# A change to a kernel

A Trainium2 kernel in raw Bass. Each change is traced through the code before it is run; then its result is given, and at the end why.

## The inputs

From the reference program:

~~~python
D_MODEL = 2048
BATCH = 1
SEQ = 512
DEPTH = 1
N_META = 16
MIX_WIDTH = D_MODEL
RWKV_WIDTH = MIX_WIDTH // 2
RWKV_HEAD_DIM = 64
RWKV_HEADS = RWKV_WIDTH // RWKV_HEAD_DIM
RWKV_LORA_W = 64
RWKV_LORA_A = 64
RWKV_SHIFT_COLS = 3 * RWKV_WIDTH + RWKV_LORA_W + RWKV_LORA_A
RWKV_COLS = RWKV_SHIFT_COLS + RWKV_WIDTH
DIFF_WIDTH = MIX_WIDTH - RWKV_WIDTH
DIFF_HEAD_DIM = 64
DIFF_V_DIM = 2 * DIFF_HEAD_DIM
DIFF_HEADS = DIFF_WIDTH // DIFF_V_DIM
DIFF_COLS = 4 * DIFF_WIDTH
IN_COLS = RWKV_COLS + DIFF_COLS
ROPE_THETA = 10000.0
Q_BLOCK = 128
NORM_EPS = 1e-6
GN_EPS = 64e-5
SUBLN_EPS = 1e-5
kernel_name = "hymba_rwkv7_diffattn_hybrid"
_drawn_inputs = setup_inputs
def setup_inputs(seed: int = 0) -> dict:
    key = jax.random.key(seed)
    ks = jax.random.split(key, 24)
    f32 = jnp.float32
    nrm = lambda k, shape, s: jax.random.normal(k, shape, f32) * s
    H, Dh = RWKV_HEADS, RWKV_HEAD_DIM
    return {
        "x": nrm(ks[0], (BATCH, SEQ, D_MODEL), 1.0),
        "meta_tokens": nrm(ks[1], (N_META, D_MODEL), 1.0),
        "pre_norm_w": 1.0 + nrm(ks[2], (DEPTH, D_MODEL), 0.05),
        "w_in": nrm(ks[3], (DEPTH, D_MODEL, IN_COLS), D_MODEL ** -0.5),
        "rwkv_mu": jax.random.uniform(ks[4], (DEPTH, RWKV_SHIFT_COLS), f32, 0.0, 1.0),
        "rwkv_w0": jax.random.uniform(ks[5], (DEPTH, RWKV_WIDTH), f32, -3.0, 1.0),
        "rwkv_w_up": nrm(ks[6], (DEPTH, RWKV_LORA_W, RWKV_WIDTH), 0.1),
        "rwkv_a0": nrm(ks[7], (DEPTH, RWKV_WIDTH), 0.1),
        "rwkv_a_up": nrm(ks[8], (DEPTH, RWKV_LORA_A, RWKV_WIDTH), 0.1),
        "rwkv_k_k": 0.85 + nrm(ks[9], (DEPTH, RWKV_WIDTH), 0.05),
        "rwkv_k_a": 1.0 + nrm(ks[10], (DEPTH, RWKV_WIDTH), 0.05),
        "rwkv_r_k": nrm(ks[11], (DEPTH, H, Dh), 0.1),
        "rwkv_gn_w": 1.0 + nrm(ks[12], (DEPTH, RWKV_WIDTH), 0.05),
        "rwkv_gn_b": nrm(ks[13], (DEPTH, RWKV_WIDTH), 0.01),
        "diff_lam_q1": nrm(ks[14], (DEPTH, DIFF_HEAD_DIM), 0.1),
        "diff_lam_k1": nrm(ks[15], (DEPTH, DIFF_HEAD_DIM), 0.1),
        "diff_lam_q2": nrm(ks[16], (DEPTH, DIFF_HEAD_DIM), 0.1),
        "diff_lam_k2": nrm(ks[17], (DEPTH, DIFF_HEAD_DIM), 0.1),
        "diff_subln_w": 1.0 + nrm(ks[18], (DEPTH, DIFF_V_DIM), 0.05),
        "w_out": nrm(ks[19], (DEPTH, MIX_WIDTH, D_MODEL), MIX_WIDTH ** -0.5),
        "post_norm_w": 1.0 + nrm(ks[20], (DEPTH, D_MODEL), 0.05),
    }
def setup_inputs(seed=0):
    import zlib
    import numpy as np
    out = dict(_drawn_inputs(seed))
    spreads = {}
    factors = {'rwkv_k_k': 200.0,
     'rwkv_gn_b': 35.274,
     'diff_lam_q1': 200.0,
     'diff_subln_w': 9.322,
     'rwkv_a0': 4.271,
     'rwkv_k_a': 3.654,
     'rwkv_gn_w': 3.952,
     'diff_lam_q2': 3.097}
    for name, (base, spread) in spreads.items():
        noise = np.random.default_rng([zlib.crc32(name.encode()), seed]).standard_normal(out[name].shape)
        drawn = base * np.exp(spread * noise) if base else spread * noise
        out[name] = __import__('jax').numpy.asarray(drawn.astype(out[name].dtype))
    for name, factor in factors.items():
        out[name] = (out[name] * factor).astype(out[name].dtype)
    return out
~~~

## The kernel

This version passes the check below. Parts that the changes do not touch are left out, as marked.

~~~python
import math
import numpy as np
import concourse.bass as bass
from concourse import mybir
from contextlib import ExitStack
F32 = mybir.dt.float32
F32R = mybir.dt.float32r
F16 = mybir.dt.float16
ALU = mybir.AluOpType
ACT = mybir.ActivationFunctionType
AX = mybir.AxisListType.X
P = 128
D = 2048
SEQ = 512
META = 16
L = SEQ + META
KT = D // P
RW = 1024
NP_ = RW // P
HD = 64
CH = 64
PAD = CH - META
TP = PAD + L
NC = TP // CH
TG = 5
TPX = TG * P
GC = 3
NG = NC // GC
SC = NC - 1
KEPT = SC - 1
V_PAIRS = ((0, 2), (4, 6), (7,))
NV = len(V_PAIRS)
UK = 4
UPT = KT // UK
RING = 4
AHEAD = 3
AHEAD_Y = 2
LORA_COL = 3 * RW
G_COL = LORA_COL + P
ATT_COL = G_COL + RW
TILE_COLS = {"rwkv": (RW, 2 * RW, 0, G_COL),
             "attn": (ATT_COL, ATT_COL + RW, ATT_COL + 2 * RW, ATT_COL + 3 * RW)}
FIRST = {"rwkv": (0, 0, META - 2, None), "attn": (None, 0, 0, None)}
N_TILES = 1 + 4 * 2 * NP_
EDGE = 248
FIRST_HALF = META + 2 * P
WARM, WARM_TURN, WARM_LO = 20, 5, 7
EPS, GN_EPS, SUB_EPS = 1e-6, 64e-5, 1e-5
LAM0 = 0.8 - 0.6 * math.exp(0.0)
C_DECAY = math.exp(-0.5)
NEG = -3.0e38
PC = {}
# ... lines 53 to 57 left out
N_PAR = _n
NORM_ORDER = (4, 0, 1, 2, 3)
FILL = 3
# ... lines 61 to 89 left out
LEVELS = 6
# ... lines 91 to 97 left out
def hybrid_layer(nc, x, meta_tokens, pre_norm_w, w_in, rwkv_mu, rwkv_w0, rwkv_w_up, rwkv_a0, rwkv_a_up,
# ... lines 99 to 101 left out
    with ctx:
        def sb(name, shape, dt=F32):
            return ctx.enter_context(nc.sbuf_tensor(name, shape, dt))
        def sem(name):
            return ctx.enter_context(nc.semaphore(name))
# ... lines 107 to 133 left out
        ARENA = 16192
        arena = sb("arena", [P, ARENA])
        taken = {}
        def carve(stage, name, n, dt=F32):
            at = taken.get(stage, 0)
            words = n if dt is F32 else n // 2
            taken[stage] = at + words
            assert taken[stage] <= ARENA, (stage, name, taken[stage])
            v = arena[:, at:at + words]
            return v if dt is F32 else v.bitcast(dt)
# ... lines 144 to 160 left out
        def several(count, name, n, dt=F32):
            return [carve("rwkv", f"{name}{b}", n, dt) for b in range(count)]
# ... lines 163 to 182 left out
        MW = META * D // P
# ... lines 184 to 221 left out
        def c32v(name):
            at, w = C32[name]
            return c32[:, at:at + w]
        def c16v(k):
            return c16[:, k * P:(k + 1) * P]
# ... lines 227 to 231 left out
        tiles = [ctx.enter_context(nc.psum_tensor(f"tile{b}", [P, 1024], F32)) for b in range(2)]
        ma = ctx.enter_context(nc.psum_tensor("ma", [P, 1024], F32))
        mb = ctx.enter_context(nc.psum_tensor("mb", [P, 1024], F32))
        S = {}
        def s(name):
            if name not in S:
                S[name] = sem(name)
            return S[name]
        arrived = [sem(f"arrived{b}") for b in range(RING)]
        block = ctx.enter_context(nc.Block())
        INV_AT, INV_SPAN, INV_STEPS = 0.6, 21.1, 15.19
        CHAIN_FROM, CHAIN_STEP = 4.7, 1.0
        TURN_AT, LEVEL_AT, LEVEL_STEP = 2.2, 3.2, 2.0
        LATE_AT, LATE_STEP = 0.85, 0.7
        GN_AT, GN_SPREAD, GN_TURN, GN_DVE = 18.5, 7.1, 9.25, (10.25, 12.2, 14.5)
        GATE_AT = 36
        ROPE_AT = (26, 39.5)
        LORA_LAG = 4
        SQ_AT = 26
        NORM_AT, LORA_AT, KK_AT = 34.49, 36.4, 39.4
        SCAN_AT, KK_DVE, E_AT = (38.55, 39.15), 40.8, 40.9
        B_AT, K_AT = 42.4, 45.3
        PADS_AT = (46.2, 48.1, 48.9, 50.3)
        AR_AT, RKP_AT, BONUS_AT, BONUS_DVE = (52.85, 55.0), 57.1, 58.37, 59.6
        MIDDLE_AT, LAST_AT = (3.1, 3.6), (24.1, 24.6)
        TILE_AT = {"rwkv": 16.1, "attn": 15.5, None: 15.5}
        LEVEL_1 = 1.6
        MASK_AFTER = (2, 3)
        LAST_COLS = [[slice(0, D)]] * 2 + [[slice(0, D // 2), slice(D // 2, D)]] * 2
        def inv_at(g, step):
            return INV_AT + INV_SPAN * g + INV_SPAN * step / INV_STEPS
        def level_at(g, l, step):
            return inv_at(g, LEVEL_AT + LEVEL_STEP * (l - 1) + step)
        def chain_at(g, step, late, work):
            if late and work == "attn":
                return LATE_AT + LATE_STEP * step
            return inv_at((g + 1) % NG, CHAIN_FROM + CHAIN_STEP * step)
        def chunk_home(i, ch, late=0):
            return ch + GC * ((i - late) % 2) if ch >= NC - GC else ch
        def w_end_of(i, late=0):
            return w_ends[(i - late) % 2]
        def groups_so_far(i, g, late=0):
            return i * NG + (g + 1 - NG * (1 + late))
        def chunks_so_far(i, ch, late=0):
            return (i - 1 - late) * NC + ch + 1
        def states_so_far(i, ch, late=0):
            return (i - 1 - late) * SC + ch + 1
        def kept_so_far(i, ch, late=0):
            return (i - 1 - late) * KEPT + ch
        def v_turn(g, l):
            return l - 2 if g == 0 and 2 <= l < 2 + NV else None
        def rwkv_work(i, work, gn, group_norm, inverse, chain):
            gens = []
            if gn:
                gens += [chain(i, NG - 1, 1, work, gn), group_norm(i, work)]
            if work == "rwkv":
                for g in range(NG):
                    if g < NG - 1:
                        gens.append(chain(i, g, 0, work, gn))
                    gens.append(inverse(i, g))
            return gens
        def lo_places():
            spots = [inv_at(g, step) for g in range(NG) for step in (2.75, 4.55, 6.55, 8.55, 10.55, 12.55)]
            chosen = []
            for k in range(16):
                later = [p for p in spots if p >= 4 * k + 1.8 and p not in chosen]
                chosen.append(min(later, key=lambda p: abs(p - (4 * k + 4.5))) if later else 4 * k + 2.4)
            return chosen
        def gn_home(work):
            return tiles[1] if work == "rwkv" else mb
        def gn_at(work):
            return GN_AT if work == "rwkv" else 8.5
        FIRST_ATTN = NP_ + 1
        def attn_stage_at(i):
            return {FIRST_ATTN: 12, FIRST_ATTN + 1: 12.4, FIRST_ATTN + 2: 4.8}.get(i, 0)
        def attn_at(i, qi):
            return {FIRST_ATTN: 22.4, FIRST_ATTN + 1: 14.8, FIRST_ATTN + 2: 8}.get(i, 6.5) + 13 * qi
        def turn_lag(gn, qi):
            return 3 if gn and qi == 0 else 0
        def carried(g):
            while g[1] is not None:
                yield g[1] - KT * UK
                g[1] = next(g[0], None)
        def mixed(i):
            return ymix[:, i, :]
        def y_hi_of(k):
            return hn_hi[:, k, 0:SEQ]
        def y_lo_of(k):
            return hn_lo[:, k, 0:SEQ]
        def y_split_at(k):
            return 60.4 + 1.6 * k if k < AHEAD_Y else max(4 * k - 5.5, -1) if k < KT - 1 else 200
        def column(table, at, i):
            return table[:, at + i:at + i + 1]
        def meta_of(v):
            return v.rearrange("p (k j) t -> p j k t", j=2)[:, :, :, 0:META]
        def turn_home(j):
            return (ma, mb)[j // 2 % 2][:, j % 2 * 512:j % 2 * 512 + 2 * P]
        def turned_tokens(j):
            return j % KT, slice(META, FIRST_HALF) if j < KT else slice(FIRST_HALF, L)
        def out_banks(n):
            a, b = (tiles[0], tiles[1]) if n % 2 == 0 else (ma, mb)
            return [a[:, 0:512], a[:, 512:1024], b[:, 0:512], b[:, 512:1024]]
        def squares(act, n):
            for t in range(4):
                if t < 3 or n == 3:
                    act.wait_ge(s("rows_done"), 3 * n + t + 1)
                else:
                    act.wait_ge(s("unit_used"), UPT * N_TILES + KT * (n + 1))
                if n + t:
                    act.wait_ge(s("out_sq"), 4 * n + t)
                nc.scalar.activation(sq_junk, out_banks(n)[t], ACT.Square,
                                     accum_out=sq_sum[:, 4 * t + n:4 * t + n + 1]).then_inc(s("out_sq"), 1)
        def upto(gens, place):
            while True:
                due = [g for g in gens if g[1] is not None and g[1] <= place]
                if not due:
                    return
                g = min(due, key=lambda g: g[1])
                g[1] = next(g[0], None)
        def begin(*gens):
            return [[g, next(g, None)] for g in gens]
        def unit_of(i, k):
            return i * 16 + (UPT + k)
        class Steps:
            def __init__(self, eng, name):
                self.eng, self.sm, self.n = eng, s(name), 0
            def __call__(self, ins):
                self.n += 1
                ins.then_inc(self.sm, 1)
                self.eng.wait_ge(self.sm, self.n)
            def quiet(self, ins):
                self.n += 1
                ins.then_inc(self.sm, 1)
            def clear(self):
                if self.n:
                    self.eng.wait_ge(self.sm, self.n)
                    self.eng.sem_clear(self.sm)
                self.n = 0
        ITER = ([("rwkv", None, False), ("rwkv", "rwkv", False)] + [("rwkv", "rwkv", True)] * (NP_ - 2)
                + [("attn", "rwkv", True), ("attn", "attn", True)] + [("attn", "attn", False)] * (NP_ - 2)
                + [(None, "attn", False)])
        def iterations(body):
            for i, (proj, work, gn) in enumerate(ITER):
                body(i, proj, work, gn)
        @block.sync
        def _(sp):
            xs = x[0].rearrange("(t p) d -> p t d", p=P)
            def load_x(t):
                sp.dma_start(xin[:, t, :], xs[:, t, :]).then_inc(s(f"x_in{t}"), 16)
# ... lines 381 to 384 left out
            def load_unit(slot, col, rows0):
                src = w_in[0, rows0:rows0 + UK * P, col].rearrange("(k p) c -> p k c", p=P)
                sp.dma_start(w_raw[:, slot, :].rearrange("p (k c) -> p k c", k=UK),
                             src).then_inc(arrived[slot], 16)
            def load_lora(h):
                load_unit(h, slice(LORA_COL, LORA_COL + P), h * UK * P)
# ... lines 391 to 401 left out
            def body(i, proj, work, gn):
                if proj is None:
                    return
                first = 0 if proj == "rwkv" else NP_
                for k in range(16):
                    if k == 9 and i == 9:
                        sp.wait_ge(s("s_taken"), NP_ * SC)
                        sp.wait_ge(s("y_done"), NP_ * NG)
                        sp.dma_start(cos_t, rope_dram[:, 0:L]).then_inc(s("rope_in"), 16)
                        sp.dma_start(sin_t, rope_dram[:, L:2 * L]).then_inc(s("rope_in"), 16)
                    lora_next = k == 7 and proj == "rwkv"
                    q, h = divmod(k, UPT)
                    at = i * P + (TILE_COLS[proj][q] - first * P)
                    col = slice(at, at + P)
                    sp.wait_ge(s("lo_done"), unit_of(i, k) - (RING - 1))
                    if lora_next and i == 0:
                        sp.wait_ge(s("zeroed"), 1)
                    elif lora_next:
                        sp.wait_ge(s("z_done"), i)
                        sp.wait_ge(s("a_done"), i)
# ... lines 422 to 427 left out
            def out_units(n, features=range(KT)):
                for k in features:
                    src = w_out[0, k * P:(k + 1) * P, n * SEQ:(n + 1) * SEQ]
                    sp.wait_ge(s("lo_done"), n * KT + (UPT * N_TILES + k - (RING - 1)))
                    sp.dma_start(w_raw[:, k % RING, :], src
                                 ).then_inc(arrived[k % RING], 16)
# ... lines 434 to 451 left out
        def _(pe):
# ... lines 453 to 466 left out
            def keep_clock(count):
                for _ in range(count):
                    mm(tiles[0][:, 512:512 + P], ident, ident, start=True, stop=True)
            def lora_part(j):
                part, k = divmod(j, KT)
                at, tok, n = ((512 - FIRST_HALF, 0, FIRST_HALF), (512, FIRST_HALF, L - FIRST_HALF))[part]
                h, c = divmod(k, UK)
                cols = slice(c * P, (c + 1) * P)
                pe.wait_ge(s("hn_lo_made"), j + 1)
                pe.wait_ge(s("lo_done"), h + 1)
                for n_, (w, t) in enumerate(((w_hi, hn_hi), (w_hi, hn_lo), (w_lo, hn_hi))):
                    last = mm(tiles[0][:, at:at + n], w[:, h, cols], t[:, k, tok:tok + n],
                              start=(k == 0 and n_ == 0), stop=(k == KT - 1 and n_ == 2))
                if part and c == UK - 1:
                    last.then_inc(s("unit_used"), 1)
# ... lines 482 to 565 left out
            def inv_pe(i, g):
# ... lines 567 to 572 left out
                def turned_x(l):
                    vg = v_turn(g, l)
                    if vg is not None:
                        pe.wait_ge(s("v_taken"), (i - 1) * NV + vg + 1)
                    for c in range(GC):
                        last = mm(bank(1, c), bl(x16, c), ident16, start=True, stop=True)
                    last.then_inc(s("xt_done"), 1)
# ... lines 580 to 598 left out
                for l in range(1, LEVELS):
# ... lines 600 to 619 left out
                    vg = v_turn(g, l)
                    if vg is not None:
                        for c, ch in enumerate(V_PAIRS[vg]):
                            last = mm(bank(1, c), xv[:, ch * CH:(ch + 2) * CH], c32v("centre"), start=True, stop=True)
# ... lines 624 to 640 left out
            def chain_pe(i, g, late, work, gn):
                b = g % 2
                n = groups_so_far(i, g, late)
                for c in range(GC):
# ... lines 645 to 653 left out
                    if ch > 0:
                        pe.wait_ge(s("s_taken"), states_so_far(i, ch - 1, late))
                        if g > 0 and c == 0:
                            pe.wait_ge(s("y_taken"), n - 1)
                    o = mb[:, 0:P]
# ... lines 659 to 675 left out
            def attn_stage_pe(i, gn):
                n = i - NP_
                at = attn_stage_at(i)
                yield at
                if gn:
                    pe.wait_ge(s("inv_taken"), NP_ * NG)
                else:
                    pe.wait_ge(s("o_made"), n - 1)
                pe.wait_ge(s("tile_freed"), i * 4)
                for m in range(4):
                    nc.tensor.transpose(ma[:, m * P:(m + 1) * P], xr[:, m * P:(m + 1) * P], ident)
                nc.tensor.transpose(ma[0:META, 512:512 + P], xr[:, 512:L], ident).then_inc(s("vt_turned"), 1)
            def attn_pe(i, gn):
                n = i - NP_
                for qi in range(4):
                    base = attn_at(i, qi)
                    c = n * 4 + (qi - 3)
                    width = META + (qi + 1) * P
                    yield base
                    if qi == 0:
                        if gn:
                            pe.wait_ge(s("y_made"), NP_)
                        pe.wait_ge(s("roped"), n * 2)
                        pe.wait_ge(s("vt_taken"), n * 2)
                    else:
                        pe.wait_ge(s("at_taken"), c - 1)
                        pe.wait_ge(s("o_taken"), c - 1)
                    spans = ((EDGE, 0, L // 2), (512, L // 2, L // 2)) if qi == 3 else ((0, 0, width),)
                    for at, key, w in spans:
                        for m, o in ((0, ma), (1, mb)):
                            rows = slice(m * HD, (m + 1) * HD)
                            last = mm(o[:, at:at + w], q_rot[rows, qi * P:(qi + 1) * P], kr[rows, key:key + w],
                                      start=True, stop=True)
                            if key + w == width:
                                last.then_inc(s("score_done"), 1)
                    yield base + 7 + turn_lag(gn, qi)
                    pe.wait_ge(s("combined"), c)
                    for m in range(qi + 1):
                        nc.tensor.transpose(ma[:, m * P:(m + 1) * P], prob[0][:, m * P:(m + 1) * P], ident)
                    m = qi + 1
                    nc.tensor.transpose(ma[0:META, 512:512 + P], prob[0][:, m * P:m * P + META],
                                        ident).then_inc(s("at_turned"), 1)
                    yield base + 10 + turn_lag(gn, qi)
                    pe.wait_ge(s("at_taken"), c)
                    o = mb[:, 0:P]
                    for m in range(qi + 1):
                        mm(o, attn_t[:, m * P:(m + 1) * P], vt[:, m * P:(m + 1) * P], start=(m == 0), stop=False)
                    m = qi + 1
                    mm(o, attn_t[:, 4 * P:5 * P], vt[:, m * P:(m + 1) * P], start=False,
                       stop=True).then_inc(s("pv_done"), 1)
                at = attn_at(i, 3)
                yield at + 14
                pe.wait_ge(s("o_scaled"), n)
                for m in range(4):
                    last = nc.tensor.transpose(ma[:, m * P:(m + 1) * P], o_sb[:, m * P:(m + 1) * P], ident)
                last.then_inc(s("o_turned"), 1)
            def out_rows(n, k, t):
                bank = out_banks(n)[t]
                y = slice(t * P, (t + 1) * P)
                mm(bank, y_hi_of(k)[:, y], w_hi[:, k % RING, :], start=(k == 0), stop=False)
                mm(bank, y_hi_of(k)[:, y], w_lo[:, k % RING, :], start=False, stop=False)
                return mm(bank, y_lo_of(k)[:, y], w_hi[:, k % RING, :], start=False, stop=(k == KT - 1))
            def out_feature(n, k, gens=(), rows=range(4)):
# ... lines 739 to 741 left out
                for t in rows:
# ... lines 743 to 745 left out
                    if t == rows[-1]:
                        last.then_inc(s("unit_used"), 1)
                    elif k == KT - 1:
                        last.then_inc(s("rows_done"), 1)
                    upto(gens, 4 * k + t)
            def fill(k):
                pe.wait_ge(s("o_taken"), NP_ * 4)
                pe.wait_ge(s("lo_done"), UPT * N_TILES + KT + k + 1)
                for t in (2, 3):
                    out_rows(1, k, t)
            def body(i, proj, work, gn):
# ... lines 757 to 759 left out
                if proj == "rwkv":
                    gens.append(stage_pe(i))
                gens = begin(*gens) + begin(*late)
                late.clear()
                if proj is None:
                    upto(gens, -1)
                    out_feature(0, 0, gens, rows=(2, 3, 0, 1))
# ... lines 767 to 774 left out
                for k in range(16):
                    q, h = divmod(k, UPT)
                    if proj is not None:
                        u = unit_of(i, k)
                        g = i * 4 + (q + 1)
                        if h == 0 and (i or q):
                            pe.wait_ge(s("tile_freed"), g - 1)
                            if work == "rwkv" and q == 0:
                                pe.wait_ge(s("bonus_taken"), i)
                            if work == "rwkv" and gn and q == 2:
                                pe.wait_ge(s("gn_scaled"), i - 1)
                            if proj == "rwkv" and q == 3:
                                pe.wait_ge(s("kk_made"), i + 1)
                        pe.wait_ge(s("lo_done"), u + 1)
                    for c in range(UK):
                        if proj is not None:
                            last = feature_tile(tiles[(q + 1) % 2], h, h, c, FIRST[proj][q],
                                                gens if work == "rwkv" else (), k * UK + c)
                            if c == UK - 1:
                                last.then_inc(s("unit_used"), 1)
                        upto(gens, k * UK + c)
                if i in (FIRST_ATTN, FIRST_ATTN + 1):
                    late.extend(carried(g) for g in gens if g[1] is not None)
                else:
                    upto(gens, 1000)
# ... lines 800 to 802 left out
            for n in range(1, 4):
                if n >= 2:
                    pe.wait_ge(s("out_taken"), 4 * (n - 1))
                for k in range(KT if n < 3 else KT - RING):
                    out_feature(n, k, rows=range(2 if n == 1 and k < FILL else 4))
            for t in range(4):
                for k in range(KT - RING, KT):
# ... lines 810 to 814 left out
        def _(act):
            A = nc.scalar.activation
            steps = Steps(act, "act_step")
            def split_hi(u, slot, turn):
                act.wait_ge(arrived[slot], turn * 16)
                if u >= RING:
                    act.wait_ge(s("unit_used"), u - (RING - 1))
                nc.scalar.copy(w_hi[:, slot, :], w_raw[:, slot, :]).then_inc(s("hi_done"), 1)
            def square_sum(t, n, cols=slice(0, D)):
                act.wait_ge(s(f"x_in{t}" if t < 4 else "meta_in"), 16)
                if n:
                    act.wait_ge(s("norm_sq"), n)
                v = xin[:, t, cols] if t < 4 else xm
                w = v.shape[-1]
                A(junk[:, 0:w], v, ACT.Square, accum_out=norm_s[:, t:t + 1]).then_inc(s("norm_sq"), 1)
# ... lines 830 to 845 left out
            for j in range(2 * KT):
# ... lines 847 to 850 left out
                if j == 1:
                    split_hi(1, 1, 1)
                elif j == 3:
                    square_sum(3, 4)
                elif j in (8, 11):
                    split_hi(j // 3, j // 3, 1)
                elif j == 12:
                    act.wait_ge(s("norm_pow"), 5)
                    v = xin[:, 3, D // 2:]
                    A(v, v, ACT.Copy, scale=norm_s[:, 13:14]).then_inc(s("x_second3"), 1)
                elif j - KT in (10, 14):
                    u = UPT + (j - KT - 10) // UK
                    split_hi(u, u % RING, 2)
# ... lines 864 to 873 left out
            def swap_halves(f):
                swap, src, w = ((q_swap, xk, SEQ), (k_swap, xv, L))[f]
                for rows in range(0, P, HD // 2):
                    other = rows ^ (HD // 2)
                    A(swap[rows:rows + HD // 2, 0:w], src[other:other + HD // 2, 0:w],
                      ACT.Copy).then_inc(s("swapped"), 1)
# ... lines 880 to 901 left out
            def sq_act(i, work):
                yield SQ_AT
                act.wait_ge(s("tile_freed"), i * 4 + 2)
                if work == "rwkv":
                    act.wait_ge(s("bonus_taken"), i)
                act.wait_ge(s("zeroed"), 1)
                A(rkp[:, 0:TP], xk[:], ACT.Square, scale=column(par, PC["k_k"], i)).then_inc(s("sq_made"), 1)
            def gn_act(i, work):
                n = i - 1
                yield gn_at(work) + 2.5
                act.wait_ge(s("y_taken"), n * NG)
                act.wait_ge(s("tile_freed"), i * 4 + 1)
                A(t512b, ysum, ACT.Square).then_inc(s("y_squared"), 1)
                yield gn_at(work) + (GN_SPREAD if work == "rwkv" else 6)
                act.wait_ge(s("gn_powed"), n)
                A(t512b.rearrange("p (m d) -> p m d", d=HD), gn_pow.unsqueeze(2).broadcast_to([P, 8, HD]),
                  ACT.Copy).then_inc(s("gn_spread"), 1)
# ... lines 919 to 963 left out
            def gate_act(i, gn):
                yield GATE_AT
                if gn:
                    act.wait_ge(s("y_made"), i - 1)
                act.wait_ge(s("tile_freed"), i * 4 + 1)
                A(gate2[:], gate[:], ACT.Copy).then_inc(s("gate_moved"), 1)
            def inv_act(i, g):
                b = g % 2
                n = groups_so_far(i, g)
                W, H = GC * P, GC * CH
# ... lines 974 to 991 left out
                def take_xt(l):
                    act.wait_ge(s("xt_done"), n * 5 + (l - 5))
                    for rows in halves:
                        last = A(g3(xt16)[rows, :, rows], g3(ma[:, 512:512 + W])[rows, :, rows], ACT.Copy)
                    last.then_inc(s("xt_taken"), 1)
                for l in range(1, LEVELS):
# ... lines 998 to 1003 left out
                    vg = v_turn(g, l)
                    if vg is not None:
                        yield level_at(g, l, 1.7)
                        act.wait_ge(s("v_turned"), (i - 1) * NV + vg + 1)
# ... lines 1008 to 1011 left out
                        for h in range(2 - n_pairs, 2):
                            homes = [chunk_home(i, ch + h) for ch in V_PAIRS[vg]]
                            cs = slice(homes[0], homes[-1] + 1, homes[-1] - homes[0] or 1)
                            A(suv[top, cs, bottom], m3[halves[h], :, bottom], ACT.Copy)
                            last = A(suv[bottom, cs, top], m3[halves[h], :, top], ACT.Copy)
# ... lines 1017 to 1019 left out
            def chain_act(i, g, late, work, gn):
# ... lines 1021 to 1038 left out
                act.wait_ge(s("y_done"), n)
                if g == 0 and i > 1:
                    act.wait_ge(s("gn_scaled"), i - 1)
                c0 = 1 if g == 0 else 0
# ... lines 1043 to 1047 left out
            def attn_act(i, gn):
# ... lines 1049 to 1062 left out
                    act.wait_ge(s("y_made"), NP_)
                else:
                    act.wait_ge(s("o_made"), n - 1)
                act.wait_ge(s("tile_freed"), i * 4 + 1)
                A(gate2[:], gate[:], ACT.Copy).then_inc(s("gate_moved"), 1)
                for qi in range(4):
                    base = attn_at(i, qi)
                    c = n * 4 + (qi - 3)
                    at = EDGE if qi == 3 else 0
                    width = META + (qi + 1) * P
                    for m, o in ((0, ma), (1, mb)):
                        yield base + 3 + m
                        act.wait_ge(s("neg_made"), c * 2 + (m - 1))
                        A(prob[m][:, 0:width], o[:, at:at + width], ACT.Exp, scale=HD ** -0.5,
                          bias=at_neg[:, m:m + 1], accum_out=at_sum[:, m:m + 1]).then_inc(s("exp_made"), 1)
                    yield base + 8 + turn_lag(gn, qi)
                    act.wait_ge(s("at_turned"), c)
                    w = (qi + 1) * P
                    steps.quiet(A(attn_t[:, 0:w], ma[:, 0:w], ACT.Copy))
                    A(attn_t[0:META, 512:512 + P], ma[0:META, 512:512 + P], ACT.Copy).then_inc(s("at_taken"), 1)
                    yield base + 11.5 + turn_lag(gn, qi)
                    act.wait_ge(s("o_taken"), c)
                    A(o_sq, o_sb[:, qi * P:(qi + 1) * P], ACT.Square,
                      accum_out=at_var[:, qi:qi + 1]).then_inc(s("o_squared"), 1)
            def weights_act(i):
                for k in range(KT):
                    yield k * UK + 0.8
                    if i or k:
                        split_hi(unit_of(i, k + AHEAD), (k + AHEAD) % RING, i * 4 + (2 + (k + AHEAD) // UPT))
            def split_y_act(features):
                for k in features:
                    yield y_split_at(k)
                    act.wait_ge(s("unit_used"), UPT * N_TILES - (UPT - 1 - k // UK))
                    act.wait_ge(s("y_made" if k < NP_ else "o_made"), k % NP_ + 1)
                    A(y_hi_of(k), ymix[:, k, :], ACT.Copy).then_inc(s("y_hi"), 1)
            def body(i, proj, work, gn):
                gens = rwkv_work(i, work, gn, gn_act, inv_act, chain_act)
                if work == "attn":
                    gens.append(attn_act(i, gn))
                if work == "rwkv":
                    gens.append(gate_act(i, gn))
                if proj == "rwkv":
                    gens += [sq_act(i, work), stage_act(i)]
                if proj is not None:
                    gens.append(tile_act(i, proj, work, gn))
                else:
                    gens.append(split_y_act(range(AHEAD_Y, KT)))
                if i == FIRST_ATTN + NP_ - 2:
                    gens.append(split_y_act(range(AHEAD_Y)))
                gens = begin(*gens) + begin(*late)
                late.clear()
                gens += begin(weights_act(i))
                if i in (FIRST_ATTN, FIRST_ATTN + 1):
                    upto(gens, KT * UK - 0.5)
                    late.extend(carried(g) for g in gens if g[1] is not None)
                else:
                    upto(gens, 1000)
# ... lines 1120 to 1131 left out
        def _(pool):
            T = nc.gpsimd.tensor_tensor
            def split_lo(u, slot):
                pool.wait_ge(s("hi_done"), u + 1)
                T(w_lo[:, slot, :], w_raw[:, slot, :], w_hi[:, slot, :].bitcast(F32),
                  ALU.subtract).then_inc(s("lo_done"), 1)
# ... lines 1138 to 1146 left out
            def powed(done, out_, in_, w, name, n):
                pool.wait_ge(s(done), n)
                T(out_[:, 0:w], in_[:, 0:w], power[:, 0:w], ALU.pow).then_inc(s(name), 1)
            def split_lo_behind(u, slot):
                pool.wait_ge(s("lo_done"), u)
                split_lo(u, slot)
            def norm_pool(i):
                yield NORM_AT - 1.5
                powed("n2_taken", kk_pow, kk_small, 2 * TG, "kk_powed", i + 1)
            def gn_pool(i, work):
                yield gn_at(work) + 5
                powed("var_taken", gn_pow, gn_small, 8, "gn_powed", i - 1)
            def weights_pool(i, proj, work, gn):
                for k in range(KT):
                    yield k * UK + 1.6
                    if work == "attn" and proj is not None and gn and k == 0:
                        split_lo_behind(unit_of(i, k + AHEAD), (k + AHEAD) % RING)
                    elif work != "rwkv":
                        split_lo(unit_of(i, k + AHEAD), (k + AHEAD) % RING)
            def attn_pool(i, gn):
                yield attn_at(i, 3) + 12.7
                powed("ovar_taken", at_pow, at_var, 4, "o_powed", i - NP_)
            def body(i, proj, work, gn):
                gens = []
                if proj == "rwkv":
                    gens.append(norm_pool(i))
                if gn:
                    gens.append(gn_pool(i, work))
                if work == "attn":
                    gens.append(attn_pool(i, gn))
                gens = begin(*gens) + begin(*late)
                late.clear()
                gens += begin(weights_pool(i, proj, work, gn))
                if i in (FIRST_ATTN, FIRST_ATTN + 1):
                    upto(gens, KT * UK - 0.5)
                    late.extend(carried(g) for g in gens if g[1] is not None)
                else:
                    upto(gens, 1000)
# ... lines 1185 to 1191 left out
        def _(dve):
            V = nc.vector
            steps = Steps(dve, "dve_step")
            TT, STT, TS = V.tensor_tensor, V.scalar_tensor_tensor, V.tensor_scalar
            def variance(t, total):
                TS(norm_s[:, 5 + t:6 + t], total, 1.0 / D, EPS, ALU.mult, ALU.add).then_inc(s("norm_var"), 1)
            def scaled(t, half):
                v = xin[:, t, half * (D // 2):(half + 1) * (D // 2)]
                TS(v, v, norm_s[:, 10 + t:11 + t], None, ALU.mult).then_inc(s(f"x_second{t}" if half else f"x_scaled{t}"), 1)
            def take_lo(j):
                k, tokens = turned_tokens(j)
                dve.wait_ge(s("hn_hi_made"), j + 1)
                STT(hn_lo[:, k, tokens], turn_home(j), par[:, PC["pre"] + k:PC["pre"] + k + 1],
                    hn_hi[:, k, tokens].bitcast(F32), ALU.mult, ALU.subtract).then_inc(s("hn_lo_made"), 1)
# ... lines 1206 to 1236 left out
            for j in range(2 * KT):
                take_lo(j)
                if j == 3:
                    dve.wait_ge(s("norm_sq"), 5)
                    variance(3, norm_s[:, 3:4])
                elif j in (5, 8, 10):
                    dve.wait_ge(s("norm_pow"), 5 if j == 10 else 4)
                    scaled(*{5: (2, 0), 8: (2, 1), 10: (3, 0)}[j])
                elif j == KT:
                    TS(om_mu[:], par[:, 0:25], -1.0, 1.0, ALU.mult, ALU.add)
                    TS(half_w0[:], par[:, PC["w0"]:PC["w0"] + 8], 0.5, None, ALU.mult)
# ... lines 1248 to 1276 left out
            def tile_dve(i, proj, work, gn):
                for q in range(3):
                    yield 20 if q == 0 and gn and work == "attn" else 16 * q + TILE_AT[work] + ((0.65, 0.65, 3.4)[q] if work == "rwkv" else 0.1)
                    o = tiles[(q + 1) % 2]
                    xt = (xk, xv, xr)[q]
                    if proj == "rwkv":
                        dve.wait_ge(s("x_based"), i * 3 + (q + 1))
                        skip = FIRST[proj][q]
                        STT(xt[:, PAD + 1 + skip:TP], o[:, EDGE + skip:EDGE + L - 1], column(par, (8, 16, 0)[q], i),
                            xt[:, PAD + 1 + skip:TP], ALU.mult, ALU.add).then_inc(s("tile_freed"), 1)
                    else:
                        dve.wait_ge(s("unit_used"), i * 16 + (8 + 4 * q))
                        if work == "rwkv" and q == 1:
                            dve.wait_ge(s("bonus_taken"), NP_)
                            dve.wait_ge(s("v_turned"), NP_ * NV)
                        elif work == "rwkv":
                            dve.wait_ge(s("pads_made"), (NP_ - 1) * NG + 1 if q == 0 else NP_ * NG)
                        else:
                            if q < 2:
                                dve.wait_ge(s("roped"), (i - NP_) * 2 + (q - 1))
                            else:
                                dve.wait_ge(s("vt_turned"), i - NP_)
                        n, at = (SEQ, 0) if FIRST[proj][q] is None else (L, EDGE)
                        V.tensor_copy(xt[:, 0:n], o[:, at:at + n]).then_inc(s("tile_freed"), 1)
                yield 63.6
                dve.wait_ge(s("gate_tanh"), i + 1)
                STT(gate[:], tanh_g[:], 1.0, tiles[0][:, 0:SEQ], ALU.add, ALU.mult).then_inc(s("tile_freed"), 1)
# ... lines 1304 to 1320 left out
            def by_chunk(v):
                return v[:, 0:TP].rearrange("p (c t) -> p c t", c=NC)
            def ar_pads(cs, h):
                rows = halves[h]
                STT(ar5[rows, cs, 0, h, :], by_chunk(kk)[rows, cs], -1.0, e0[rows, cs], ALU.mult, ALU.mult)
                ins = TT(ar5[rows, cs, 1, h, :], by_chunk(xr)[rows, cs], e1[rows, cs], ALU.mult)
                if h:
                    ins.then_inc(s("pads_made"), 1)
            def stage_dve(i):
                n = i + 1
                yield NORM_AT + 0.8
                dve.wait_ge(s("n2_done"), n)
                TS(kk_small, tiles[0][:, 0:2 * TG], 1e-24, None, ALU.max).then_inc(s("n2_taken"), 1)
                for part, at in enumerate(SCAN_AT):
                    yield at
                    dve.wait_ge(s("decay_made"), n)
                    cut = (slice(0, 5 * CH), slice(5 * CH, TP))[part]
                    V.tensor_tensor_scan(tmp[:, cut], inside[:, cut], tmp[:, cut], 0.0, ALU.mult,
                                         ALU.add).then_inc(s("cum_made"), 1)
                yield KK_DVE
                dve.wait_ge(s("kk_turned"), n)
                STT(kk, xk[:], column(par, PC["k_k"], i), tiles[0][:, 0:TP], ALU.mult, ALU.mult).then_inc(s("kk_made"), 1)
                yield B_AT
                dve.wait_ge(s("e_made"), n * 2)
                dve.wait_ge(s("a_made"), n)
                dve.wait_ge(s("kk_made"), n)
                STT(tmp[:, 0:TP], kp, 1.0, kk, ALU.add, ALU.mult).then_inc(s("b_made"), 1)
                yield K_AT
                dve.wait_ge(s("k_scaled"), n)
                TT(kp, kp, xk[:], ALU.mult).then_inc(s("k_made"), 1)
                yield PADS_AT[0]
                dve.wait_ge(s("k_made"), n)
                dve.wait_ge(s("b_made"), n)
                if i:
                    dve.wait_ge(s("bk_turned"), i * NG)
                for h, rows in enumerate(halves):
                    TT(bk[rows, :, halves[1 - h]], by_chunk(kp)[rows], by_chunk(emi)[rows], ALU.mult)
                    yield PADS_AT[h + 1]
                for h, rows in enumerate(halves):
                    STT(bk[rows, :, rows], by_chunk(tmp)[rows], 0.5, by_chunk(emi)[rows], ALU.mult, ALU.mult)
                    yield (PADS_AT[3], AR_AT[0])[h]
                dve.wait_ge(s("tile_freed"), i * 4 + 4)
                if i:
                    dve.wait_ge(s("u_done"), (i - 1) * NC + GC)
                for h in range(2):
                    ar_pads(slice(0, GC), h)
                    yield AR_AT[1]
                yield RKP_AT
                STT(rkp[:, 0:TP], xr[:], column(par, PC["r_k"], i), kp, ALU.mult,
                    ALU.mult).then_inc(s("rkp_made"), 1)
                yield BONUS_DVE
                dve.wait_ge(s("bonus_done"), n)
                TT(mixed(i), tiles[1][:, 0:SEQ], xv[:, CH:TP], ALU.mult).then_inc(s("bonus_taken"), 1)
            def lo_dve(i):
                for k, place in enumerate(lo_places()):
                    yield place
                    u, slot = unit_of(i, k + AHEAD), (k + AHEAD) % RING
                    dve.wait_ge(s("hi_done"), u + 1)
                    dve.wait_ge(s("lo_done"), u)
                    TT(w_lo[:, slot, :], w_raw[:, slot, :], w_hi[:, slot, :].bitcast(F32),
                       ALU.subtract).then_inc(s("lo_done"), 1)
            def rest_dve(i, gn):
                yield MIDDLE_AT[0]
                if gn:
                    dve.wait_ge(s("y_done"), (i - 1) * NG - 1)
                for h in range(2):
                    ar_pads(slice(GC, 2 * GC), h)
                    yield MIDDLE_AT[1]
                yield LAST_AT[0]
                if gn:
                    dve.wait_ge(s("u_done"), (i - 1) * NC)
                for h in range(2):
                    ar_pads(slice(2 * GC, NC), h)
                    yield LAST_AT[1]
                yield chain_at(0, 0, 0, work="rwkv") - 0.5
                if gn:
                    dve.wait_ge(s("y_done"), (i - 1) * NG)
                for rows in halves:
                    ins = V.memset(suv[rows, 0, rows], 0.0)
                ins.then_inc(s("state_zeroed"), 1)
            def inv_dve(i, g):
                b = g % 2
                n = groups_so_far(i, g)
                W, H = GC * P, GC * CH
                g3 = lambda v: v.rearrange("p (c t) -> p c t", c=GC)
                at = C32["masks"][0]
                def masked(dst, rows, h):
                    src = ma[rows, h * 512:h * 512 + W].rearrange("p (c k t) -> p c k t", c=GC, k=2)
                    m = c32[rows, at:at + 2 * CH].rearrange("p (k t) -> p k t", k=2)
                    return TT(dst, src, m.unsqueeze(1).broadcast_to([HD, GC, 2, CH]), ALU.mult)
# ... lines 1411 to 1426 left out
                def mask_k(h):
                    other = halves[1 - h]
                    m = c32[other, at:at + 2 * CH].rearrange("p (k t) -> p k t", k=2)
                    corner = ar5[other, cs, :, h, :]
                    TT(corner, corner, m.unsqueeze(1).broadcast_to([HD, GC, 2, CH]), ALU.mult).then_inc(s("k_masked"), 1)
# ... lines 1432 to 1477 left out
            def rope_parts(f, n):
                src, swap, table = ((xk, q_swap, slice(META, L)), (xv, k_swap, slice(0, L)))[f]
                w = table.stop - table.start
                dve.wait_ge(s("tile_freed"), (n + NP_) * 4 + f - 2)
                if n > 1:
                    dve.wait_ge(s("roped"), n * 2 + f - 3)
                steps.quiet(TT(turned_cos[f], src[:, 0:w], cos_t[:, table], ALU.mult))
                dve.wait_ge(s("swapped"), n * 8 + 4 * f - 4)
                steps(TT(swap, swap, sin_t[:, table], ALU.mult))
            def next_rope(i):
                for f in range(2):
                    yield ROPE_AT[f]
                    rope_parts(f, i + 1 - NP_)
            def attn_dve(i, gn):
# ... lines 1492 to 1510 left out
                for qi in range(4):
                    base = attn_at(i, qi)
                    c = n * 4 + (qi - 3)
                    at = EDGE if qi == 3 else 0
                    width = META + (qi + 1) * P
                    for m, o in ((0, ma), (1, mb)):
                        yield base + 1 + m
                        dve.wait_ge(s("score_done"), c * 2 + (m - 1))
                        d = o[:, at + width - P:at + width]
                        steps(TT(d, d, c32v("causal"), ALU.add))
                        steps(V.reduce_max(at_max[:, m:m + 1], o[:, at:at + width], AX))
                        TS(at_neg[:, m:m + 1], at_max[:, m:m + 1], -HD ** -0.5, None,
                           ALU.mult).then_inc(s("neg_made"), 1)
                    yield base + 5
                    dve.wait_ge(s("exp_made"), c * 2)
                    steps(V.reciprocal(at_inv, at_sum))
                    steps(STT(at_share, at_sum[:, 0:1], at_inv[:, 1:2], minus_lam[:], ALU.mult, ALU.mult))
                    STT(prob[0][:, 0:width], prob[1][:, 0:width], at_share, prob[0][:, 0:width], ALU.mult,
                        ALU.add).then_inc(s("combined"), 1)
                    yield base + 11 + turn_lag(gn, qi)
                    dve.wait_ge(s("pv_done"), c)
                    TS(o_sb[:, qi * P:(qi + 1) * P], mb[:, 0:P], at_inv[:, 0:1], None,
                       ALU.mult).then_inc(s("o_taken"), 1)
                at = attn_at(i, 3)
                yield at + 12.5
                dve.wait_ge(s("o_squared"), n * 4)
                TS(at_var, at_var, 1.0 / P, SUB_EPS, ALU.mult, ALU.add).then_inc(s("ovar_taken"), 1)
                yield at + 13
                dve.wait_ge(s("o_powed"), n)
                o3 = o_sb.rearrange("p (m d) -> p m d", m=4)
                TT(o3, o3, at_pow.unsqueeze(2).broadcast_to([P, 4, P]), ALU.mult).then_inc(s("o_scaled"), 1)
                yield at + 14.5
                dve.wait_ge(s("o_turned"), n)
                dve.wait_ge(s("gate_moved"), i)
                STT(mixed(i - 1), gate2[:], gate_sub[:], ma[:, 0:SEQ], ALU.mult, ALU.mult).then_inc(s("o_made"), 1)
            def split_y_dve(features):
                for k in features:
                    yield y_split_at(k) + 0.1
                    dve.wait_ge(s("y_hi"), k + 1)
                    TT(y_lo_of(k), ymix[:, k, :], y_hi_of(k).bitcast(F32), ALU.subtract).then_inc(s("y_lo"), 1)
            def body(i, proj, work, gn):
                gens = rwkv_work(i, work, gn, gn_dve, inv_dve, chain_dve)
                if work == "attn":
                    gens.append(attn_dve(i, gn))
                    if proj is not None:
                        gens.append(next_rope(i))
                if work == "rwkv":
                    gens += [rest_dve(i, gn), lo_dve(i)]
                if proj == "rwkv":
                    gens.append(stage_dve(i))
                gens.append(tile_dve(i, proj, work, gn) if proj is not None else split_y_dve(range(AHEAD_Y, KT)))
                if i == FIRST_ATTN + NP_ - 2:
                    gens.append(split_y_dve(range(AHEAD_Y)))
                gens = begin(*gens) + begin(*late)
                late.clear()
                if i in (FIRST_ATTN, FIRST_ATTN + 1):
                    upto(gens, KT * UK - 0.01)
                    late.extend(carried(g) for g in gens if g[1] is not None)
                else:
                    upto(gens, 1000)
                    steps.clear()
            steps.clear()
            late = []
            iterations(body)
            dve.wait_ge(s("post_in"), 16)
            def taken_out(n, t):
                cols = slice(n * SEQ, (n + 1) * SEQ)
                dve.wait_ge(s("out_sq"), 4 * n + t + 1)
                TT(proj_out[:, t, cols], out_banks(n)[t], post_b[:, cols], ALU.mult).then_inc(s("out_taken"), 1)
            def total(t):
                dve.wait_ge(s("out_sq"), 12 + t + 1)
                TS(sq_tot[:, t:t + 1], sq_sum[:, 4 * t + 3:4 * t + 4], 1.0 / D, sq_three[:, t:t + 1], ALU.mult,
                   ALU.add).then_inc(s("tot_made"), 1)
            def rows_out(t, part=0):
                if part == 0:
                    dve.wait_ge(s("tot_powed"), t + 1)
                    dve.wait_ge(s("out_taken"), 12 + t + 1)
                cols = LAST_COLS[t][part]
                STT(proj_out[:, t, cols], proj_out[:, t, cols], sq_tot[:, 4 + t:5 + t], x_again[t][:, cols],
                    ALU.mult, ALU.add).then_inc(s("out_made"), 1)
# ... lines 1591 to 1610 left out
INPUTS = ("x", "meta_tokens", "pre_norm_w", "w_in", "rwkv_mu", "rwkv_w0", "rwkv_w_up", "rwkv_a0", "rwkv_a_up",
          "rwkv_k_k", "rwkv_k_a", "rwkv_r_k", "rwkv_gn_w", "rwkv_gn_b", "diff_lam_q1", "diff_lam_k1",
          "diff_lam_q2", "diff_lam_k2", "diff_subln_w", "w_out", "post_norm_w")
def kernel(**inputs):
# ... lines 1615 to 1619 left out
    for name, a in [(n, inputs[n]) for n in INPUTS] + list(tables.items()):
        a = np.ascontiguousarray(a)
        arrays[name] = a
        args.append(nc.dram_tensor(name, a.shape, mybir.dt.from_np(a.dtype), kind="ExternalInput").ap())
    out = nc.dram_tensor("out", (1, SEQ, D), F32, kind="ExternalOutput").ap()
# ... lines 1625 to 1628 left out
~~~

## The check

Each version is built for the chip and then run in the instruction-level simulator with its race detector on. The run must end, and the outputs must be finite and agree with the reference within bounds. A version can fail by a data race, a semaphore race, a deadlock, NaN or inf, wrong values, a read of memory that it has not written, or a refusal by the build. The simulator fills memory that was never written with NaN and refuses most reads of bytes that still belong to an earlier tile.

## Change 1, to the kernel above

~~~diff
--- before.py
+++ after.py
@@ -1159,9 +1159,9 @@
             def weights_pool(i, proj, work, gn):
                 for k in range(KT):
                     yield k * UK + 1.6
-                    if work == "attn" and proj is not None and gn and k == 0:
+                    if i == FIRST_ATTN + 2 and k == 0:
                         split_lo_behind(unit_of(i, k + AHEAD), (k + AHEAD) % RING)
-                    elif work != "rwkv":
+                    elif work != "rwkv" and not gn:
                         split_lo(unit_of(i, k + AHEAD), (k + AHEAD) % RING)
             def attn_pool(i, gn):
                 yield attn_at(i, 3) + 12.7
@@ -1555,7 +1555,9 @@
                     if proj is not None:
                         gens.append(next_rope(i))
                 if work == "rwkv":
-                    gens += [rest_dve(i, gn), lo_dve(i)]
+                    gens.append(rest_dve(i, gn))
+                if work == "rwkv" or gn:
+                    gens.append(lo_dve(i))
                 if proj == "rwkv":
                     gens.append(stage_dve(i))
                 gens.append(tile_dve(i, proj, work, gn) if proj is not None else split_y_dve(range(AHEAD_Y, KT)))
~~~

### Trace

1. The diff, hunk by hunk.
- Hunk 1 (Pool, `weights_pool`): the test for `split_lo_behind` becomes `i == FIRST_ATTN + 2 and k == 0`. Plain `split_lo` gains `and not gn`. Touched: `w_lo`, `w_raw`, `w_hi`, `hi_done`, `lo_done`.
- Hunk 2 (DVE, `body`): `lo_dve(i)` is added when `work == "rwkv" or gn`; `rest_dve` keeps its condition. Same buffers and semaphores.

2. Which iterations change? `NP_ = RW // P` is 8, so `FIRST_ATTN` is 9. `ITER` gives: i=0 (rwkv, None), i=1 (rwkv, rwkv, no gn), i=2..7 with gn, i=8 (attn, rwkv, gn), i=9 (attn, attn, gn), i=10..15 (attn, attn, no gn), i=16 (None, attn). Only i=9 has `work != "rwkv"` with `gn`. So i=9's sixteen low splits move from Pool to DVE, and the DVE-to-Pool handover moves from the start of i=9 to the start of i=10.

3. Is every unit split exactly once? `unit_of(i, k)` is 16i+4+k with `UPT` 4, and the split index is k+`AHEAD`=k+3. At i=9, DVE covers 151 to 166. At i=10, k=0, Pool begins at 167. Coverage has no gap and no duplicate.

4. Do all DVE splits of i=9 get emitted before its cut? `upto(gens, KT * UK - 0.01)` stops at 63.99. For k=15 `lo_places` finds no spot at or above 61.8 (the last is 0.6+42.2+21.1·12.55/15.19 = 60.23) and uses 62.4. For k=14 it is 60.23, for k=13 57.45. All are emitted in i=9.

5. Could the added DVE work block itself? Unit 151 (k=0) is needed by PE at place 12 and split a few places after its high half; `tile_dve` at place 20 waits `unit_used` 152, later in the queue. q=1 at 31.6 waits 156, which needs unit 155 (k=4), aimed at 20.5. q=2 waits 160, needing unit 159 (k=8), aimed at 36.5. The printed waits give no cycle. Parts of `attn_dve` and `gn_dve` are left out and are not judged.

6. Are the moved operands legal? `TT(w_lo..., w_raw..., w_hi...bitcast(F32), ALU.subtract)` on VectorE is the same SBUF operation over 128 partitions. Closed.

7. Does the handover to Pool remain ordered? At i=10, k=0, the new test asks for i == 11, so it fails. The `elif work != "rwkv" and not gn` branch runs plain `split_lo(167, 3)`. Its only wait is `pool.wait_ge(s("hi_done"), u + 1)`, here 168; it then increments `lo_done`.

8. Does `hi_done` 168 imply that DVE finished units 164, 165 and 166? ACT's `split_hi` waits `unit_used` at u-3 = 164. PE's matching uses end with unit 163, which waits `lo_done` 164. So the chain proves low splits only through unit 163. Units 164 to 166 are DVE's k=13, 14, 15 of i=9, and they wait for `hi_done` 165 to 167, all reached before 168. Nothing makes DVE complete them first.

9. Is some earlier Pool instruction a barrier? In i=9 Pool has `gn_pool` at 8.5+5=13.5, waiting `var_taken`, far before unit 164. `attn_pool(9)` sits at 22.4+39+12.7=74.1, carried to 10.1 in i=10, after place 1.6. No barrier results. The Trainium skill's overview states that the engines run in parallel and synchronize only through semaphores.

10. What follows? With `lo_done` at 164, DVE's increment for 164 and Pool's for 167 are concurrent. PE's wait for unit 164, `pe.wait_ge(s("lo_done"), u + 1)` = 165, can be met by Pool's increment. PE could then read `w_lo` slot 0 before DVE writes it. DVE's own `dve.wait_ge(s("lo_done"), u)` for 165 and 166, and SP's `lo_done` waits, are likewise ambiguous.

11. Does the guard at i=11 help? There, `split_lo_behind` at unit 183 waits `lo_done` 183, but units 167 to 182 are Pool's own. It comes sixteen units after the engine change, so the handover at unit 167 stays unguarded.

12. Forecast: coverage and DVE placement hold, but Pool's increment at unit 167 is unordered with DVE's at 164 to 166. The first fault expected is a semaphore race on `lo_done`; a data race on `w_lo` would be its consequence and ranks second.

Verdict before the run: it fails with a semaphore race (chance of passing: 4 in 100).

### Result

The version failed with a semaphore race.

~~~text
SemaphoreRace: Pool (I-14721) increments semaphore 113:lo_done from 167 to 168 and is not ordered after SP (I-436)'s wait for it >= 167, which can be met by DVE (I-17528) (incremented it to 167) and also by this update: on hardware the wait may pass after either.
~~~

## Trying a fix

Step 10 found this fault: Pool's 167-to-168 increment is unit 167, DVE's increment to 167 is unit 166, and SP's wait for 167 precedes its load of unit 170. Unit 167's split must itself wait for `lo_done` 167, so the guard must name `FIRST_ATTN + 1`.

~~~diff
--- before.py
+++ after.py
@@ -1160,5 +1160,5 @@
                 for k in range(KT):
                     yield k * UK + 1.6
-                    if i == FIRST_ATTN + 2 and k == 0:
+                    if i == FIRST_ATTN + 1 and k == 0:
                         split_lo_behind(unit_of(i, k + AHEAD), (k + AHEAD) % RING)
                     elif work != "rwkv" and not gn:
~~~

At i=10, k=0 Pool now waits for `lo_done` 167, so its increment follows every DVE increment that the earlier waits count. Unit 183 becomes a plain split behind Pool's own. The new risk is a deadlock: DVE's last split is placed at 62.4 in i=9, and its printed work before that needs nothing that Pool does after the new wait. The left-out parts of `attn_dve` and `gn_dve` keep a small doubt. Chance of passing: 91 in 100.

The patched version passed the check.

The run confirms that `lo_done` is ordered at the handover and that the run ends, which settles the forecast's doubt about left-out lines for this build; the patched version was not run on a chip. The patch cures the fault and keeps the move of i=9's splits to DVE. It gives up the overlap of unit 167's split with DVE's unit 166; units 164 and 165 were ordered before it already, as the hindsight shows. The printed lines show no other handover to mend.

## Why change 1 failed

The message reports an increment that is not ordered after a wait which it can also meet. Such an increment is safe when it is ordered after that wait, or after the increments that the wait counted; with the guard moved to i = 11, Pool's for unit 167 was ordered after neither. Before the change, `split_lo_behind` at i = 9 supplied that order. On hardware the harm could be real: SP, let through early, could reload `w_raw` slot 2 (the load call is left out) before DVE has read unit 166.

The trace in hindsight. Steps 7 and 9 hold, and step 8 is right about unit 166, which decided it. Step 8 is wrong that nothing makes DVE complete units 164 and 165 first. At i = 10 ACT runs the carried `attn_act(9)` at 64.4 - 64 = 0.4, before `split_hi` of unit 167 at 0.8, and waits there for `neg_made` 7 (with `n` = 1, as in `attn_pe`; the line that sets it on ACT is left out). DVE makes that count at 22.4 + 39 + 1 = 62.4, behind units 164 and 165 at 57.45 and 60.23 in its in-order queue. Unit 166 has the same place, 62.4, but comes later, because `attn_dve` stands before `lo_dve` in `gens`.

So `hi_done` 168 does imply the low splits through unit 165. Step 10 is wrong that Pool's increment is concurrent with DVE's for 164, that it can meet PE's wait for 165, and that DVE's own waits for 165 and 166 are ambiguous; step 12's "164 to 166" should be 166 alone. What remains is a wait for 167: SP's, which step 10 mentions only in passing and the message names, and PE's for unit 166. Recounts hold: 60.23 for the last spot, 10.1 for the carried `attn_pool`, 183 for the misplaced guard.

Step 5 left parts of `attn_dve` and `gn_dve` unjudged; the patched version keeps the `lo_dve` move and passes, so it has no deadlock there. The data race on `w_lo` that step 12 ranked second did not show in the patched version.

To carry over. When a change moves work between two engines that increment one counting semaphore, find the iteration where the counter's owner changes and check that each of the new owner's increments is ordered, directly or through other engines, after every wait that it could meet without being counted, or after the increments that the wait counted. A wait for the old owner's last increment is one way to get that order.
